# A change to a kernel

A Trainium2 kernel in Tile. Each change is traced through the code before it is run; then its result is given, and at the end why.

## The inputs

From the reference program:

~~~python
D_MODEL = 1024
BATCH = 1
SEQ = 512
DEPTH = 2
N_Q_HEADS = 8
N_KV_HEADS = 2
HEAD_DIM = 64
Q_GROUP = N_Q_HEADS // N_KV_HEADS
WINDOW = 128
BLOCK = 128
ROPE_THETA = 500000.0
ROT_DIM = HEAD_DIM // 4
ATTN_WIDTH = N_Q_HEADS * HEAD_DIM
KV_WIDTH = N_KV_HEADS * HEAD_DIM
NEG_INF = -1e30
CONV_WIDTH = D_MODEL // 2
CONV_K = 3
SSM_WIDTH = D_MODEL // 2
SSM_GROUP = 16
SSM_GROUPS = SSM_WIDTH // SSM_GROUP
SSM_STATE = 64
DT_MIN = 1e-3
DT_MAX = 1e-1
N_BRANCH = 3
GATE_WIDTH = N_BRANCH * D_MODEL
FFN_HIDDEN = -(-8 * D_MODEL // (3 * 256)) * 256
NORM_EPS = 1e-6
IN_SIZES = (ATTN_WIDTH, KV_WIDTH, KV_WIDTH, CONV_WIDTH, CONV_WIDTH, CONV_WIDTH, SSM_WIDTH, GATE_WIDTH)
IN_COLS = sum(IN_SIZES)
IN_SPLITS = tuple(int(v) for v in np.cumsum(IN_SIZES)[:-1])
kernel_name = "hybrid_gated_swa_conv_s5_block"
~~~

The reference program's inputs, by name, type and shape:

~~~text
x: float32 [1, 512, 1024]
norm_mix: float32 [2, 1024]
w_in: float32 [2, 1024, 5888]
b_gate: float32 [2, 3072]
attn_sinks: float32 [2, 8]
w_attn_o: float32 [2, 512, 1024]
conv_w: float32 [2, 3, 512]
w_conv_o: float32 [2, 512, 1024]
ssm_a_re: float32 [2, 32, 64]
ssm_a_im: float32 [2, 32, 64]
ssm_b_re: float32 [2, 32, 64, 16]
ssm_b_im: float32 [2, 32, 64, 16]
ssm_c_re: float32 [2, 32, 16, 64]
ssm_c_im: float32 [2, 32, 16, 64]
ssm_d: float32 [2, 512]
ssm_log_dt: float32 [2, 32]
w_ssm_glu: float32 [2, 512, 512]
w_ssm_o: float32 [2, 512, 1024]
w_mix_o: float32 [2, 1024, 1024]
norm_ffn: float32 [2, 1024]
w_ffn_in: float32 [2, 1024, 5632]
w_ffn_out: float32 [2, 2816, 1024]
norm_final: float32 [1024]
~~~

## The kernel

This version passes the check below. Parts that the changes do not touch are left out, as marked.

~~~python
from contextlib import ExitStack
import numpy as np
import concourse.bass as bass
import concourse.tile as tile
from concourse import mybir
from concourse._compat import with_exitstack
F32 = mybir.dt.float32
F32R = mybir.dt.float32r
I32 = mybir.dt.int32
AF = mybir.ActivationFunctionType
ALU = mybir.AluOpType
PSUM = bass.MemoryType.PSUM
P = 128
D = 1024
S = 512
DEPTH = 2
KT = D // P
NH = 8
NKV = 2
HD = 64
NB = S // P
ROT = 16
HALF = ROT // 2
THETA = 500000.0
CW = 512
GRP = 16
NSTATE = 64
TJ = 4
NCK = S // TJ
FFN = 2816
EPS = 1e-6
SSM_AT = [
    (1, 2, 13, 15, 18, 22, 31),
    (14, 15, 17, 19, 22, 26, 32),
    (18, 19, 22, 24, 27, 30, 33),
    (23, 24, 27, 29, 31, 34, 35),
]
TAB_AT = [(0, 3), (20, 21)]
ATT_AT, ATT_LAG = (0, 1, 3, 5, 7), 4
FGROUPS = [(0, 6), (6, 12), (12, 18), (18, 22)]
NPLAIN = 6
FIRST = 2
NF = FFN // P
HS = S // 2
OFF_K, OFF_V, OFF_CB, OFF_CC, OFF_CX, OFF_U, OFF_G = 512, 640, 768, 1280, 1792, 2304, 2816
V_NM, V_NF, V_BG, V_CW, V_SD, V_SK, V_LEN = 0, 8, 16, 40, 52, 56, 64
V_FIN = DEPTH * V_LEN
V_ALL = V_FIN + 8
@with_exitstack
def hybrid_kernel(ctx, tc, xin, wst, wsp, vec, ssp, ssb, sbt, cst, out):
    nc = tc.nc
    V, A, T = nc.vector, nc.scalar, nc.tensor
    cp = ctx.enter_context(tc.tile_pool(name="cp", bufs=1))
    wp = ctx.enter_context(tc.tile_pool(name="wp", bufs=3))
    up = ctx.enter_context(tc.tile_pool(name="up", bufs=1))
    sp = ctx.enter_context(tc.tile_pool(name="sp", bufs=2))
    ps = ctx.enter_context(tc.tile_pool(name="ps", bufs=1, space=PSUM))
    dr = ctx.enter_context(tc.tile_pool(name="dr", bufs=1, space=bass.MemoryType.DRAM))
    NU2 = 58
    NHI, NLO, NRAW, NPART = 5, 5, 2, 5
    AHEAD, FETCHED = 48, 2
    def u2(shape, dt=F32, name="u2"):
        return up.tile(shape, dt, tag="u2", bufs=NU2, name=name)
    def mmps(shape, name):
        return ps.tile(shape, F32, tag="mm", bufs=4, name=name)
    def auxps(shape, name):
        return ps.tile(shape, F32, tag="aux", bufs=4, name=name)
    def small(shape, name, dt=F32, bufs=2):
        return sp.tile(shape, dt, tag=name, bufs=bufs, name=name)
    vecs = cp.tile([P, V_ALL], F32, name="vecs")
    csts = cp.tile([P, 4 * P + NB * ROT + 2 * GRP], F32, name="csts")
# ... lines 72 to 75 left out
    ones = cp.tile([P, P], F32, name="ones")
    nc.gpsimd.memset(ones, 1.0)
    A.activation(small([P, 1], "warm"), ones[:, 0:1], AF.Square)
    pwarm = mmps([P, P], "pwarm")
    for _ in range(9):
        T.matmul(pwarm, ones, ones, start=True, stop=True)
    items = []
    def plan(*sizes):
        for n in sizes:
            items.append((plan.chunks, n))
            plan.chunks += 1
    plan.chunks = 0
    pairs = 0
    for l in range(DEPTH):
        plan(*[1024] * 22)
        for b in range(3):
            plan(*([1024] * KT + [S] * 12 if b == 2 else [1024] * 2 + [S, 1024] * 6 + [S] * 2))
        plan(*[1024] * KT)
        for f0, f1 in FGROUPS:
            for f in range(f0, f1):
                if f < NPLAIN:
                    plan(1024, 1024)
                else:
                    items.append((pairs, None))
                    pairs += 1
            per = 8 // (f1 - f0)
            plan(*[per * (f1 - f0) * P] * (8 // per))
    plan(1024)
    ready = []
    loaded = [0]
    raws = []
    def wraw(name, dt=F32):
        return wp.tile([P, 1024], dt, tag="part", bufs=NPART, name=name)
    def whi(name="whi", dt=F32R):
        return wp.tile([P, 1024], dt, tag="whi", bufs=NHI, name=name)
    def wlo(name="wlo", dt=F32R):
        return wp.tile([P, 1024], dt, tag="wlo", bufs=NLO, name=name)
    def fetch_chunk(queue=nc.sync, parts=1):
        i, n = items[loaded[0]]
        loaded[0] += 1
        if n is None:
            r1, r2, h4 = wraw("r1"), wraw("r2"), u2([P, S], F32R, "h4")
            nc.gpsimd.dma_start(r2, wsp[i, :, 1024:2048])
            nc.gpsimd.dma_start(h4, wsp[i, :, 2048 : 2048 + S])
            nc.gpsimd.dma_start(r2, wsp[i, :, 2048:3072], accum_op=ALU.add)
            nc.gpsimd.dma_start(r1, wsp[i, :, 0:1024])
            raws.append((i, r1, r2, h4))
            return None
        raw = wp.tile([P, 1024], F32, tag="raw", bufs=NRAW, name="raw")
        n //= parts
        cuts = [slice(j * n, (j + 1) * n) for j in range(parts)]
        for c in cuts:
            dma = queue.dma_start(raw[:, c], wst[i, :, c])
        raws.append((raw, cuts))
        return dma
    def lo_of(lo, raw, hi):
        V.tensor_tensor(out=lo, in0=raw, in1=hi.bitcast(F32), op=ALU.subtract)
        return lo
    def rest_of(lo, hi, src):
        A.activation(lo, hi.bitcast(F32), AF.Copy, scale=-1.0)
        nc.gpsimd.dma_start(lo, src, accum_op=ALU.add)
        return lo
    fetched = [0]
    def item_steps():
        if not raws:
            fetch_chunk()
        got = raws.pop(0)
        while sum(1 + (len(x) > 3) for x in raws) < fetched[0] and loaded[0] < len(items):
            fetch_chunk()
        if len(got) == 2:
            raw, cuts = got
            hi, lo = whi(), wlo()
            for c in cuts:
                A.copy(hi[:, c], raw[:, c])
                yield
                lo_of(lo[:, c], raw[:, c], hi[:, c])
                yield
            ready.append((cuts[-1].stop * 3 // P, (hi, lo)))
            return
        i, r1, r2, h4 = got
        a, b = slice(0, S), slice(S, 2 * S)
        p4 = (h4, rest_of(u2([P, S], F32R, "l4"), h4, wsp[i, :, 2048 : 2048 + S]))
        yield
        h1 = whi("h1")
        A.copy(h1, r1)
        r3 = wraw("r3")
        V.tensor_tensor(out=r3[:, a], in0=r2[:, a], in1=r1[:, a], op=ALU.add)
        yield
        V.tensor_tensor(out=r3[:, b], in0=r3[:, a], in1=r1[:, b], op=ALU.add)
        yield
        h2 = whi("h2")
        A.copy(h2, r2)
        p1 = (h1, lo_of(wlo("l1"), r1, h1))
        yield
        h3 = whi("h3")
        A.copy(h3, r3)
        p2 = (h2, lo_of(wlo("l2"), r2, h2))
        yield
        p3 = (h3, lo_of(wlo("l3"), r3, h3))
        part = lambda p, c: (p[0][:, c], p[1][:, c])
        ready.append((44,
            dict(a11=part(p1, a), a12=part(p1, b), s1=part(p2, a), s3=part(p2, b),
                 s2=part(p3, a), s4=part(p3, b), a22=part(p4, a))
        ))
        yield
    def load_chunk():
        for _ in item_steps():
            pass
    feeding = []
    def feed(steps=1000):
        while steps and sum(n for n, _ in ready) < AHEAD and (feeding or raws or loaded[0] < len(items)):
            if not feeding:
                feeding.append(item_steps())
            if next(feeding[0], "end") == "end":
                feeding.pop()
            steps -= 1
    def take():
        while not ready:
            feed(1)
        return ready.pop(0)[1]
    def chunk():
        w = take()
        feed()
        return w
    def mm3(o, w, x, start, stop, more=False):
        (wh, wl), (xh, xl) = w, x
        for i, (a, b) in enumerate(((wh, xh), (wh, xl), (wl, xh))):
            T.matmul(o, a, b, start=start and i == 0, stop=stop and i == 2, skip_group_check=more)
    def gemm(o, w, kcols, xs):
        n = len(xs)
        for k in range(n):
            c = kcols(k)
            mm3(o, (w[0][:, c], w[1][:, c]), xs[k], k == 0, k == n - 1)
    def split(src, scale, shape=(P, S), hi=None, lo=None, on_v=False):
        if hi is None:
            hi, lo = u2(list(shape), F32R, "hi"), u2(list(shape), F32R, "lo")
        if scale is None:
            A.copy(hi, src)
            V.tensor_tensor(out=lo, in0=src, in1=hi.bitcast(F32), op=ALU.subtract)
        else:
            if on_v:
                V.tensor_scalar(out=hi, in0=src, scalar1=scale, scalar2=None, op0=ALU.mult)
            else:
                A.activation(hi, src, AF.Copy, scale=scale)
            V.scalar_tensor_tensor(
                out=lo, in0=src, scalar=scale, in1=hi.bitcast(F32), op0=ALU.mult, op1=ALU.subtract
            )
        return hi, lo
    def norm_accumulate(x, ssum, n=S):
        sq = u2([P, n], F32, "sq")
        A.activation(sq, x, AF.Square)
        if ssum is None:
            return sq
        V.tensor_tensor(out=ssum, in0=ssum, in1=sq, op=ALU.add)
        return ssum
    def norm_steps(ssum, got, n=NB, bank=auxps):
        pm = bank([P, n], "pm")
        parts = ssum if isinstance(ssum, list) else [ssum]
        for i in range(n):
            for j, part in enumerate(parts):
                T.matmul(
                    pm[:, i : i + 1], part[:, i * P : (i + 1) * P], ones[:, 0:1],
                    start=j == 0, stop=j == len(parts) - 1,
                )
        ms = small([P, n], "n_ms")
        V.tensor_scalar(out=ms, in0=pm, scalar1=1.0 / D, scalar2=EPS, op0=ALU.mult, op1=ALU.add)
        half = small([P, n], "n_half", I32)
        V.tensor_scalar(out=half, in0=ms.bitcast(I32), scalar1=1, scalar2=None, op0=ALU.logical_shift_right)
        y0 = small([P, n], "n_y0", I32)
        V.tensor_scalar(out=y0, in0=half, scalar1=-1.0, scalar2=float(0x5F3759DF), op0=ALU.mult, op1=ALU.add)
        hs = small([P, n], "n_hs")
        V.tensor_scalar(out=hs, in0=ms, scalar1=-0.5, scalar2=None, op0=ALU.mult)
# ... lines 248 to 261 left out
    def broadcast_of(pr, want_r2=False):
        rb = u2([P, S], F32, "rb")
        A.copy(rb, pr)
        r2 = None
        if want_r2:
            r2 = u2([P, S], F32, "r2")
            V.tensor_tensor(out=r2, in0=rb, in1=rb, op=ALU.mult)
        return rb, r2
    def vcol(l, base, i):
        return vecs[:, l * V_LEN + base + i : l * V_LEN + base + i + 1]
    def ts(out, in0, s1, s2, o0, o1=None):
        if s2 is None:
            V.tensor_scalar(out=out, in0=in0, scalar1=s1, scalar2=None, op0=o0)
        else:
            V.tensor_scalar(out=out, in0=in0, scalar1=s1, scalar2=s2, op0=o0, op1=o1)
        return out
    def tt(out, a, b, op):
        V.tensor_tensor(out=out, in0=a, in1=b, op=op)
        return out
    def stt(out, a, s, b, o0, o1):
        V.scalar_tensor_tensor(out=out, in0=a, scalar=s, in1=b, op0=o0, op1=o1)
        return out
    KC = lambda k: slice(k * P, (k + 1) * P)
    PARTS = [(g2, j) for g2 in range(2) for j in range(TJ)]
    def rows_of_part(g2, j):
        return slice((g2 * TJ + j) * GRP, (g2 * TJ + j + 1) * GRP)
# ... lines 288 to 296 left out
    first = item_steps()
# ... lines 298 to 312 left out
        pus, got = [auxps([P, S], "pu") for _ in range(4)], []
# ... lines 314 to 324 left out
    b_cs = []
    def u_evacuated(pus, norm, got):
        b_cs.append(wraw("b_c").rearrange("p (i q h) -> p i q h", i=4, q=16))
        nc.sync.dma_start(b_cs[-1], ssb[:, len(b_cs) - 1])
        next(norm)
        rb, r2 = broadcast_of(got[1], True)
# ... lines 331 to 344 left out
    def q_products(pq, ws, kks, ns):
        for kk in kks:
            for n in ns:
                for k in (2 * kk, 2 * kk + 1):
                    c = slice((k % 2) * S, (k % 2) * S + S)
                    mm3(
                        pq[n], [xg[k][i][:, n * P : (n + 1) * P] for i in range(2)],
                        [ws[kk][i][:, c] for i in range(2)], k == 0, k == KT - 1,
                    )
    def first_products(ssum):
        u = u_products(ssum)
        pq, ws = [mmps([P, S], "pqb") for _ in range(NB - 1)], [chunk()]
        q_products(pq, ws, [0], range(NB - 1))
        u = u_evacuated(*u)
        ws.append(chunk())
        q_products(pq, ws, [1], range(NB - 1))
        pq.append(mmps([P, S], "pqb"))
        q_products(pq, ws, [0, 1], [NB - 1])
        return u + ((pq, ws),)
# ... lines 364 to 367 left out
    uts, rcol, rb, r2, qprod = first_products(ssum)
    NQ = 16
    LQ = DEPTH * NQ
    sspt = cp.tile([P, 3, LQ], F32, name="sspt")
    with tc.issue_after(third.ins):
        nc.sync.dma_start(sspt, ssp)
    hb = cp.tile([P, DEPTH, 24], F32, name="hb")
    sink8 = cp.tile([P, DEPTH, NH], F32, name="sink8")
# ... lines 376 to 379 left out
    def tiny(dt=F32, shape=(P, LQ)):
        _n[0] += 1
        return cp.tile(list(shape), dt, name=f"ssm_c{_n[0]}")
    def tmp(dt=F32, shape=(P, LQ)):
        return sp.tile(list(shape), dt, tag="ssm_tmp", bufs=8, name="ssm_tmp")
    MAGIC = 12582912.0
    def round_of(x, factor):
        k = tmp()
        ts(k, x, factor, MAGIC, ALU.mult, ALU.add)
        k2 = tmp()
        ts(k2, k, MAGIC, None, ALU.subtract)
        return k2
    def exp_of(x0):
# ... lines 393 to 402 left out
        ei = sp.tile([P, LQ], I32, tag="ssm_ei", bufs=1, name="ssm_ei")
# ... lines 404 to 416 left out
        h2 = tt(tmp(), h, h, ALU.mult)
# ... lines 418 to 420 left out
        def poly(n0):
            cs = [(-1) ** i / fact[2 * i + n0] for i in range(7)]
            p = ts(tmp(), h2, cs[6], None, ALU.mult)
            for i in range(5, 0, -1):
                p = stt(tmp(), p, cs[i], h2, ALU.add, ALU.mult)
            return p, cs[0]
# ... lines 427 to 431 left out
    def double_angle(c, s):
        s2 = stt(tiny(), s, 2.0, c, ALU.mult, ALU.mult)
        t = tt(tmp(), s, s, ALU.mult)
        c2 = ts(tiny(), t, -2.0, 1.0, ALU.mult, ALU.add)
        return c2, s2
# ... lines 437 to 440 left out
    pw = cp.tile([P, 2, TJ + 1, LQ], F32, name="pw")
# ... lines 442 to 445 left out
    for lo_, hi_, by in ((2, 3, 1), (3, 5, 2)):
# ... lines 447 to 450 left out
        t1 = sp.tile([P, 4, LQ], F32, tag="pw_t1", bufs=1, name="pw_t1")
        t2 = sp.tile([P, 4, LQ], F32, tag="pw_t2", bufs=1, name="pw_t2")
# ... lines 453 to 467 left out
    t2 = tt(tmp(), nim, a_im, ALU.mult)
# ... lines 469 to 471 left out
    t2 = tt(tmp(), nre, a_im, ALU.mult)
# ... lines 473 to 476 left out
    for _ in range(2):
        cph, sph = double_angle(cph, sph)
        r4 = tt(tiny(), r4, r4, ALU.mult)
    pf = cp.tile([P, 2, TJ, LQ], F32, name="pf")
    fb = [f.unsqueeze(1).to_broadcast([P, TJ, LQ]) for f in (f_re, f_im)]
    p1 = [pw[:, i, 1 : TJ + 1] for i in range(2)]
    t1 = sp.tile([P, TJ, LQ], F32, tag="pw_t1", bufs=1, name="pw_t1")
    t2 = sp.tile([P, TJ, LQ], F32, tag="pw_t2", bufs=1, name="pw_t2")
# ... lines 485 to 493 left out
    pfs = cp.tile([P, 2, P], F32, name="pfs")
    A.copy(pfs, pft)
    pfd = dr.tile([TJ, DEPTH, NQ, 2, 2, NSTATE], F32, name="pfd")
    nc.sync.dma_start(pfd.rearrange("j l q i g s -> (j l q) (i g s)"), pfs.rearrange("p i n -> p (i n)"))
    bd = cp.tile([P, 2, NQ, 2, GRP], F32, name="bd")
    nc.gpsimd.memset(bd, 0.0)
    kpad = cp.tile([P, 2, 2 * TJ - 1, GRP], F32, name="kpad")
    nc.gpsimd.memset(kpad, 0.0)
    def cplx(o_re, o_im, a, b, t1, t2):
        tt(t1, a[0], b[0], ALU.mult)
        tt(t2, a[1], b[1], ALU.mult)
        tt(o_re, t1, t2, ALU.subtract)
        tt(t1, a[0], b[1], ALU.mult)
        tt(t2, a[1], b[0], ALU.mult)
        tt(o_im, t1, t2, ALU.add)
    def cplx_apart(o, a, b, shape, neg_im=False):
        t = u2([P, 2] + shape[1:], F32, "apt")
        t1, t2 = t[:, 0], t[:, 1]
# ... lines 512 to 522 left out
    def ssm_params(l, store):
        qs = slice(l * NQ, (l + 1) * NQ)
        b_c = b_cs[l]
        fb = [f[:, qs].unsqueeze(2).to_broadcast([P, NQ, GRP]) for f in (f_re, f_im)]
        cplx_apart([bd[:, 0], bd[:, 1]], [b_c[:, 0], b_c[:, 1]], fb, [P, NQ, GRP])
        store.append(b_c)
    def ssm_tables(l, half, store):
        nq = NQ // 2
        qs = slice(l * NQ + half * nq, l * NQ + (half + 1) * nq)
# ... lines 532 to 552 left out
    def ssm_octet(l, o, ut, store, yso):
# ... lines 554 to 563 left out
        shape = [P, 4, TJ, GRP]
        apart = [P, 4, 2, TJ, GRP]
        flat = lambda x, q: x[:, q].rearrange("p g j h -> p (g j h)")
        def powers(j0):
            return [
                pw[:, i, j0 : j0 + TJ, q0 : q0 + 4].rearrange("p j q -> p q j").unsqueeze(3).to_broadcast(shape)
                for i in range(2)
            ]
# ... lines 572 to 590 left out
        kd = dr.tile([2, GRP, 4, 2, (2 * TJ - 1) * GRP], F32, tag="kd", bufs=2, name="kd")
# ... lines 592 to 608 left out
        s4 = lambda name: u2([P, 4, NCK], F32, name)
        rt, w, t1, t2 = s4("s_r"), s4("s_w"), s4("s_t"), s4("s_t")
# ... lines 611 to 621 left out
        xs = [s4("s_x"), s4("s_x")]
        cplx(xs[0], xs[1], z, tcs, t1, t2)
        yield
        py = auxps([P, 4, NCK], "py")
# ... lines 626 to 641 left out
        A.activation(y2, y2, AF.Tanh, scale=float(np.sqrt(2.0 / np.pi)))
# ... lines 643 to 665 left out
        h1, h2 = t_[:, :, 0:HALF], t_[:, :, HALF:ROT]
# ... lines 667 to 673 left out
    def q_rows(n, pq):
        q = u2([P, NH, HD], F32, "qr")
        A.activation(q, pq.rearrange("p (h d) -> p h d", d=HD), AF.Copy, scale=rcol[:, n : n + 1])
        return turn(q, n, NH)
    def kv_rows(n, pkv, vs):
        k_ = u2([P, 2 * NKV, HD], F32, "kr")
        r = rcol[:, n : n + 1]
        kin = pkv[:, 0:P].rearrange("p (h d) -> p h d", d=HD)
        for dup in range(2):
            A.activation(k_.rearrange("p (h two) d -> p h two d", two=2)[:, :, dup], kin, AF.Copy, scale=r)
        A.activation(vs[:, n], pkv[:, P : 2 * P], AF.Copy, scale=r)
        return turn(k_, n, 2 * NKV)
    def attention(l, n, qkf, vs, kt, ot):
# ... lines 687 to 695 left out
        split(pk, None, hi=kt[0][:, :, ko], lo=kt[1][:, :, ko])
# ... lines 697 to 699 left out
        def scores(k):
# ... lines 701 to 733 left out
            return st
        def turned(st):
            pts = []
            for kb in range(1 if n == 0 else 2):
                pT = auxps([P, 4, P], "pT")
                for h in range(4):
                    T.transpose(pT[:, h], st[h // 2][:, h % 2, kb * P : (kb + 1) * P], ident)
                pt = u2([P, 4, P], F32, "pt")
                A.copy(pt, pT)
                pts.append(pt)
            return pts
        def values(k, pts):
            po = auxps([P, 2, P], "po")
            for kb, pt in enumerate(pts):
                v = vs[:, n if kb == n % 2 else n - 1, k * HD : (k + 1) * HD]
                for par in range(2):
                    T.matmul(
                        po[64 * par : 64 * par + 64], v, pt[:, 2 * par : 2 * par + 2],
                        start=kb == 0, stop=kb == len(pts) - 1,
                    )
            for j in range(2):
                split(po[:, j], None, hi=ot[2 * k + j][0][:, toks], lo=ot[2 * k + j][1][:, toks])
# ... lines 756 to 765 left out
    for l in range(DEPTH):
# ... lines 767 to 770 left out
        def aside():
            for g in list(side):
                if next(g, "end") == "end":
                    side.remove(g)
        def run(units):
            for _ in units:
                aside()
# ... lines 778 to 788 left out
        blocks = []
# ... lines 790 to 798 left out
        def attention_layer():
            for t in range(3 * ATT_LAG + ATT_AT[-1] + 1):
                for n in range(NB):
                    if t - ATT_LAG * n in ATT_AT:
                        next(blocks[n])
                yield
        cv = []
        def conv_units():
            for m in range(4):
# ... lines 808 to 823 left out
                tt(y, y, rb, ALU.mult)
                cv.append(split(y, None))
                yield
        merged = [None] * KT
        mg = [None] * KT
        def gate(b, m):
            pg = mmps([P, S], "pg")
            gemm(pg, chunk(), KC, xg)
            g = u2([P, S], F32, "g")
            tt(g, pg, rb, ALU.mult)
            A.activation(g, g, AF.Tanh, scale=0.5, bias=hb[:, l, b * 8 + m : b * 8 + m + 1])
            return g
        def project(b, m, op, g):
            py = mmps([P, S], "py")
            gemm(py, chunk(), KC, op)
            if merged[m] is None:
                merged[m] = u2([P, S], F32, "merged")
                stt(merged[m], g, 1.0, py, ALU.add, ALU.mult)
                return
            gv, pv = g, py
            if b == 2:
                gv = g.rearrange("p (c j) -> p c j", j=TJ)
                pv = py.rearrange("p (j c) -> p c j", j=TJ)
            stt(gv, gv, 1.0, pv, ALU.add, ALU.mult)
            tt(merged[m], merged[m], g, ALU.add)
            if b == 2:
                mg[m] = split(merged[m], 0.5)
        def branch_units(b, op):
            before = None
            for m in range(KT + 1):
                g = gate(b, m) if m < KT else None
                if before is not None:
                    project(b, m - 1, op, before)
                    yield
                before = g
        g2 = []
        def gate_units():
            for m in range(KT):
                g2.append(gate(2, m))
                yield
# ... lines 864 to 871 left out
        for m in range(4):
# ... lines 873 to 875 left out
            A.activation(sg, pz, AF.Tanh, scale=0.5)
            stt(sg, sg, 1.0, yso[m][0], ALU.add, ALU.mult)
            gl.append(split(sg, 0.25))
        for m in range(KT):
            project(2, m, gl, g2[m])
        xres, xg2, ssum = [], [], None
        for m in range(KT):
            w = chunk()
            px = mmps([P, S], "px")
            gemm(px, w, lambda k: slice(k * P, (k + 1) * P), mg)
            xo = u2([P, S], F32, "xres")
            nc.sync.dma_start(xo, (xin if l == 0 else xspill)[:, m])
            tt(xo, xo, px, ALU.add)
            xres.append(xo)
            xg2.append(split(xo, vcol(l, V_NF, m)))
            ssum = norm_accumulate(xo, ssum)
        rs_ = []
        norm2 = norm_steps(ssum, rs_)
        last_layer = l == DEPTH - 1
        if not last_layer:
            xspill = dr.tile([P, KT, S], F32, name="xspill")
        xg, ssum = [], None
        ops = []
        def halves_steps():
            for j in range(KT // 2):
                h1, h2 = u2([P, S], F32, "h1"), u2([P, S], F32, "h2")
                for h, k in ((h1, j), (h2, j + KT // 2)):
                    stt(h, xres[k], vcol(l, V_NF, k), rb2, ALU.mult, ALU.mult)
                yield
                b11, b12, b21, b22 = h1[:, :HS], h1[:, HS:], h2[:, :HS], h2[:, HS:]
                t12, t34 = u2([P, 2, HS], F32, "t12"), u2([P, 2, HS], F32, "t34")
                tt(t12[:, 0], b11, b12, ALU.subtract)
                stt(t12[:, 1], t12[:, 0], -1.0, b22, ALU.mult, ALU.subtract)
                tt(t34[:, 0], b22, b12, ALU.subtract)
                stt(t34[:, 1], t12[:, 1], -1.0, b21, ALU.mult, ALU.subtract)
                yield
                first = u2([P, 2, HS], F32R, "b11")
                A.copy(first[:, 0], b11)
                tt(first[:, 1], b11, first[:, 0].bitcast(F32), ALU.subtract)
                parts = []
                for t in (h2.rearrange("p (a c) -> p a c", a=2), t12, t34):
                    hi, lo = split(t, None, shape=(P, 2, HS))
                    parts += [(hi[:, i], lo[:, i]) for i in range(2)]
                    yield
                b21_, b22_, t1, t2, t3, t4 = parts
                ops.append(dict(b11=(first[:, 0], first[:, 1]), b21=b21_, b22=b22_, t1=t1, t2=t2, t3=t3, t4=t4))
                yield
        def hidden(ga, ub, hid):
            tt(ga, ga, ub, ALU.mult)
            hid.append(split(ga, None))
        def plain_tile(f, hid):
            pg, pu = mmps([P, S], "pfg"), mmps([P, S], "pfu")
            for p_ in (pg, pu):
                w = chunk()
                gemm(p_, w, KC, xg2)
                if f == 0:
                    next(norm2)
                yield
            if f == 0:
                nonlocal_rb.append(broadcast_of(rs_[1])[0])
            r = nonlocal_rb[0]
            ga, ub = u2([P, S], F32, "ga"), u2([P, S], F32, "ub")
            tt(ga, pg, r, ALU.mult)
            A.activation(ga, ga, AF.Silu)
            tt(ub, pu, r, ALU.mult)
            hidden(ga, ub, hid)
            yield
        def pair_tile(hid, beside):
            w = take()
            pb, pc, pd = mmps([P, HS], "pb"), mmps([P, HS], "pc"), auxps([P, 2, HS], "pd")
            ga, ub = u2([P, 2, HS], F32, "ga"), u2([P, 2, HS], F32, "ub")
            def product(o, a, b, start=True):
                n = len(ops)
                for k in range(n):
                    c = KC(k)
                    mm3(o, (w[a][0][:, c], w[a][1][:, c]), ops[k][b], start and k == 0, k == n - 1, more=not start)
                for g in list(beside):
                    if next(g, "end") == "end":
                        beside.remove(g)
                feed(2)
            product(pb, "a11", "b11")
            A.copy(ga[:, 0], pb)
            product(pd[:, 0], "a12", "b21")
            product(pd[:, 1], "s1", "t1")
            A.copy(ub[:, 1], pd[:, 1])
            product(pb, "s2", "t2", start=False)
            A.copy(ga[:, 1], pb)
            product(pc, "a22", "t4")
            A.copy(ub[:, 0], pc)
            product(pd[:, 1], "s4", "b22", start=False)
            product(pb, "s3", "t3", start=False)
            def evacuated():
                flat = lambda x: x.rearrange("p a c -> p (a c)")
                tt(ga, ga, pd, ALU.add)
                A.activation(ga, ga, AF.Silu)
                yield
                stt(ub, pb.unsqueeze(1).to_broadcast([P, 2, HS]), -1.0, ub, ALU.mult, ALU.subtract)
                yield
                hidden(flat(ga), flat(ub), hid)
                yield
            return evacuated()
        nonlocal_rb = []
        beside = []
        for gi, (f0, f1) in enumerate(FGROUPS):
            hid = []
            for f in range(f0, f1):
                if f < NPLAIN:
                    for _ in plain_tile(f, hid):
                        if f == 0 and nonlocal_rb:
                            rb2 = nonlocal_rb[0]
                            prep = halves_steps()
                        elif f > 0:
                            for _ in range(2):
                                next(prep, None)
                    continue
                if f == NPLAIN:
                    for _ in prep:
                        pass
                ev = pair_tile(hid, beside)
                for g in beside:
                    for _ in g:
                        pass
                beside = [ev]
            for g in beside:
                for _ in g:
                    pass
            beside = []
            nk = f1 - f0
            last = gi == len(FGROUPS) - 1
            per = 8 // nk
            wos = []
            begun = {}
            def ffn_products(m, toks, ks):
                if ks.start == 0:
                    begun[m] = mmps([P, toks.stop - toks.start], "pfo")
                j, w = m % per * nk, wos[m // per]
                for k in ks:
                    c = KC(j + k)
                    mm3(begun[m], (w[0][:, c], w[1][:, c]), [v[:, toks] for v in hid[k]], k == 0, k == nk - 1)
            def ffn_out(m, toks, ssum):
                if m not in begun:
                    ffn_products(m, toks, range(nk))
                px = begun.pop(m)
                xm = xres[m][:, toks]
                tt(xm, xm, px, ALU.add)
                if not last:
                    return None
                if not last_layer:
                    nc.sync.dma_start(xspill[:, m], xm)
                    xg.append(split(xm, vcol(l + 1, V_NM, m)))
                if last_layer and toks.start and m == 0:
                    return [ssum, norm_accumulate(xm, None, toks.stop - toks.start)]
                return norm_accumulate(xm, ssum, toks.stop - toks.start)
            if not (last and last_layer):
                for ks in (range(nk - 1), range(nk - 1, nk)):
                    for m in range(FIRST):
                        if ks.start == 0 and m % per == 0:
                            wos.append(chunk())
                        ffn_products(m, slice(0, S), ks)
                for m in range(KT):
                    if m >= FIRST and m % per == 0:
                        wos.append(chunk())
                    ssum = ffn_out(m, slice(0, S), ssum)
                continue
            halves = [slice(0, S // 2), slice(S // 2, S)]
            rs_ = [[], []]
            for m in range(KT):
                if m % per == 0:
                    wos.append(chunk())
                ssum = ffn_out(m, halves[0], ssum)
            def outputs(toks, r, on_v):
                pr = r[1]
                rb = u2([P, S // 2], F32, "rbo")
                A.copy(rb, pr)
                for m in list(range(2 * on_v, KT, 2)) + list(range(0, 2 * on_v, 2)):
                    y = u2([P, 2, S // 2], F32, "yout")
                    for j in range(2):
                        g = vecs[:, V_FIN + m + j : V_FIN + m + j + 1]
                        if m < 2 * on_v:
                            stt(y[:, j], xres[m + j][:, toks], g, pr, ALU.mult, ALU.mult)
                        else:
                            A.activation(y[:, j], xres[m + j][:, toks], AF.Copy, scale=g)
                            nc.gpsimd.tensor_tensor(out=y[:, j], in0=y[:, j], in1=rb, op=ALU.mult)
                    nc.sync.dma_start(out[:, m : m + 2, toks], y)
            norm0 = norm_steps(ssum, rs_[0], NB // 2)
            ssum = None
            for m in range(KT - 1, -1, -1):
                if m == per - 1:
                    wos[0] = chunk()
                ssum = ffn_out(m, halves[1], ssum)
# ... lines 1066 to 1068 left out
            for _ in norm_steps(ssum, rs_[1], NB // 2):
                pass
            outputs(halves[1], rs_[1], 3)
def _perm():
    o = np.arange(4)[:, None, None]
    h = np.arange(GRP)[None, :, None]
    g = np.arange(8)[None, None, :]
    return ((8 * o + g) * GRP + h).reshape(-1)
def _pkc(w, c0, c1):
    k = w.shape[0] // P
    return w[:, c0:c1].reshape(k, P, c1 - c0).transpose(1, 0, 2).reshape(P, -1)
def _tiles(i, l, f):
    w = i["w_ffn_in"][l]
    return [_pkc(w, c + f * P, c + (f + 1) * P) for c in (0, FFN)]
def _pairs(i):
    st = np.zeros((DEPTH * (NF - NPLAIN), P, 3072), np.float32)
    for n in range(st.shape[0]):
        g, u = _tiles(i, n // (NF - NPLAIN), NPLAIN + n % (NF - NPLAIN))
        (a11, a12), (a21, a22) = ((w[:, :S], w[:, S:]) for w in (g, u))
        st[n] = np.concatenate([a11, a12, a21, a11, a22, a21], 1)
    return st
def _weights(i):
    pm = _perm()
    chunks = []
    for l in range(DEPTH):
        w = i["w_in"][l]
        wu = w[:, OFF_U : OFF_U + CW][:, pm]
        for kk in range(4):
            chunks.append(_pkc(wu[kk * 256 : (kk + 1) * 256], 0, CW))
        for kk in range(4):
            chunks.append(_pkc(w[kk * 256 : (kk + 1) * 256], 0, 512))
        for kk in range(2):
            chunks.append(_pkc(w[kk * 512 : (kk + 1) * 512], OFF_K, OFF_K + 256))
        for m in range(4):
            for off in (OFF_CC, OFF_CX, OFF_CB):
                chunks.append(_pkc(w, off + m * P, off + (m + 1) * P))
        wg = i["w_ssm_glu"][l][pm][:, pm]
        outs = {0: i["w_attn_o"][l], 1: i["w_conv_o"][l], 2: i["w_ssm_o"][l][pm]}
        for b in (1, 0, 2):
            gates = [_pkc(w, OFF_G + b * D + m * P, OFF_G + b * D + (m + 1) * P) for m in range(KT)]
            outp = [_pkc(outs[b], m * P, (m + 1) * P) for m in range(KT)]
            if b == 2:
                chunks += gates + [_pkc(wg, m * P, (m + 1) * P) for m in range(4)] + outp
            else:
                chunks.append(gates[0])
                for m in range(KT - 1):
                    chunks += [gates[m + 1], outp[m]]
                chunks.append(outp[KT - 1])
        for m in range(KT):
            chunks.append(_pkc(i["w_mix_o"][l], m * P, (m + 1) * P))
        fo = i["w_ffn_out"][l]
        for f0, f1 in FGROUPS:
            for f in range(f0, min(f1, NPLAIN)):
                chunks += _tiles(i, l, f)
            rows = fo[f0 * P : f1 * P]
            per = 8 // (f1 - f0)
            for m in range(0, KT, per):
                chunks.append(np.concatenate([_pkc(rows, (m + j) * P, (m + j + 1) * P) for j in range(per)], 1))
    chunks.append(chunks[-4])
    st = np.zeros((len(chunks), P, 1024), np.float32)
    for n, c in enumerate(chunks):
        st[n, :, : c.shape[1]] = c
    return st
def _layout(i):
    a = {}
    a["xin"] = np.ascontiguousarray(i["x"][0].T.reshape(KT, P, S).transpose(1, 0, 2))
    a["wst"] = _weights(i)
    a["wsp"] = _pairs(i)
    pm = _perm()
    vec = np.zeros((P, V_ALL), np.float32)
    for l in range(DEPTH):
        b = l * V_LEN
        vec[:, b + V_NM : b + V_NM + 8] = i["norm_mix"][l].reshape(KT, P).T
        vec[:, b + V_NF : b + V_NF + 8] = i["norm_ffn"][l].reshape(KT, P).T
        vec[:, b + V_BG : b + V_BG + 24] = i["b_gate"][l].reshape(24, P).T
        vec[:, b + V_CW : b + V_CW + 12] = i["conv_w"][l].reshape(12, P).T
        vec[:, b + V_SD : b + V_SD + 4] = i["ssm_d"][l].reshape(4, P).T
        vec[:, b + V_SK : b + V_SK + 8] = i["attn_sinks"][l].reshape(NKV, 2, 2).transpose(0, 2, 1).reshape(1, NH)
    vec[:, V_FIN:] = i["norm_final"].reshape(KT, P).T
    a["vec"] = vec
    ssp = np.zeros((P, 3, DEPTH * 16), np.float32)
    for n, name in enumerate(("ssm_a_re", "ssm_a_im")):
        ssp[:, n] = i[name].reshape(DEPTH, 16, 2, NSTATE).transpose(2, 3, 0, 1).reshape(P, -1)
    ld = np.repeat(i["ssm_log_dt"].reshape(DEPTH, 16, 2, 1), NSTATE, axis=3)
    ssp[:, 2] = ld.transpose(2, 3, 0, 1).reshape(P, -1)
    a["ssp"] = ssp
    ssb = np.zeros((P, DEPTH, 4, 16, GRP), np.float32)
    for n, name in enumerate(("ssm_b_re", "ssm_b_im")):
        ssb[:, :, n] = i[name].reshape(DEPTH, 16, 2, NSTATE, GRP).transpose(2, 3, 0, 1, 4).reshape(P, DEPTH, 16, GRP)
    for n, name in enumerate(("ssm_c_re", "ssm_c_im")):
        ssb[:, :, 2 + n] = i[name].reshape(DEPTH, 16, 2, GRP, NSTATE).transpose(2, 4, 0, 1, 3).reshape(P, DEPTH, 16, GRP)
    a["ssb"] = ssb
    sbt = np.zeros((2, TJ, GRP, DEPTH, 2, 16, NSTATE), np.float32)
    for n, name in enumerate(("ssm_b_re", "ssm_b_im")):
        sbt[:, :, :, :, n] = i[name].reshape(DEPTH, 16, 2, NSTATE, GRP).transpose(2, 4, 0, 1, 3)[:, None]
    a["sbt"] = sbt.reshape(P, DEPTH, 2, 16, NSTATE)
    q = np.arange(P)[:, None]
    kj = np.arange(P)[None, :]
    own, before = (np.where(ok, 0.0, -8e30).astype(np.float32) for ok in (kj <= q, kj > q))
    mask = np.concatenate([own, before, own], 1)
    inv = (np.float32(THETA) ** (-np.arange(0, ROT, 2, dtype=np.float32) / np.float32(ROT))).astype(np.float32)
    ang = (np.arange(S, dtype=np.float32)[:, None] * inv[None, :]).astype(np.float64)
    rope = np.stack([np.cos(ang), np.sin(ang)], 1).astype(np.float32)
    rope = rope.reshape(NB, P, 2, HALF).transpose(1, 0, 2, 3).reshape(P, -1)
    same = np.tile(np.eye(2 * GRP, dtype=np.float32), (4, 1))
    a["cst"] = np.concatenate([mask, np.eye(P, dtype=np.float32), rope, same], 1)
    return a
def kernel(**inputs):
    import concourse.bacc as bacc
    from concourse.bass_utils import run_bass_kernel_spmd
    arrays = _layout({k: np.asarray(v) for k, v in inputs.items()})
    nc = bacc.Bacc("TRN2", target_bir_lowering=False, num_devices=1)
    args = [
        nc.dram_tensor(n, arrays[n].shape, F32, kind="ExternalInput").ap()
        for n in ("xin", "wst", "wsp", "vec", "ssp", "ssb", "sbt", "cst")
    ]
    args.append(nc.dram_tensor("out", (P, KT, S), F32, kind="ExternalOutput").ap())
# ... lines 1186 to 1188 left out
    o = r.results[0]["out"]
    return np.ascontiguousarray(o.transpose(1, 0, 2).reshape(D, S).T)[None]
~~~

## The check

Each version is built for the chip and then run in the instruction-level simulator with its race detector on. The run must end, and the outputs must be finite and agree with the reference within bounds. A version can fail by a data race, a semaphore race, a deadlock, NaN or inf, wrong values, a read of memory that it has not written, or a refusal by the build. The simulator fills memory that was never written with NaN and refuses most reads of bytes that still belong to an earlier tile. Tile gives a tile its slot at its first write; tiles of one tag take their slots in the order in which the code first writes them, while other ready work may be reordered; a deadlock over slots is found when the kernel is built.

## Change 1, to the kernel above

~~~diff
--- before.py
+++ after.py
@@ -46,6 +46,20 @@
 V_NM, V_NF, V_BG, V_CW, V_SD, V_SK, V_LEN = 0, 8, 16, 40, 52, 56, 64
 V_FIN = DEPTH * V_LEN
 V_ALL = V_FIN + 8
+def by_halves(f0):
+    return 0 < f0 < FGROUPS[-1][0]
+def ffn_order():
+    due = None
+    for f0, f1 in FGROUPS:
+        for f in range(f0, f1):
+            yield "plain" if f < NPLAIN else "pair", f, f + 1
+            if due:
+                yield "out pairs", *due
+                due = None
+        if by_halves(f0):
+            due = f0, f1
+        else:
+            yield "out", f0, f1
 @with_exitstack
 def hybrid_kernel(ctx, tc, xin, wst, wsp, vec, ssp, ssb, sbt, cst, out):
     nc = tc.nc
@@ -91,15 +105,18 @@
         for b in range(3):
             plan(*([1024] * KT + [S] * 12 if b == 2 else [1024] * 2 + [S, 1024] * 6 + [S] * 2))
         plan(*[1024] * KT)
-        for f0, f1 in FGROUPS:
-            for f in range(f0, f1):
-                if f < NPLAIN:
-                    plan(1024, 1024)
-                else:
-                    items.append((pairs, None))
+        for what, f0, f1 in ffn_order():
+            nk = f1 - f0
+            if what == "plain":
+                plan(1024, 1024)
+            elif what == "out":
+                per = 8 // nk
+                plan(*[per * nk * P] * (8 // per))
+            else:
+                half = S if what == "pair" else nk // 2 * P
+                for _ in range(1 if what == "pair" else KT // 2):
+                    items.append((pairs, None, half))
                     pairs += 1
-            per = 8 // (f1 - f0)
-            plan(*[per * (f1 - f0) * P] * (8 // per))
     plan(1024)
     ready = []
     loaded = [0]
@@ -111,15 +128,16 @@
     def wlo(name="wlo", dt=F32R):
         return wp.tile([P, 1024], dt, tag="wlo", bufs=NLO, name=name)
     def fetch_chunk(queue=nc.sync, parts=1):
-        i, n = items[loaded[0]]
+        i, n, *half = items[loaded[0]]
         loaded[0] += 1
         if n is None:
             r1, r2, h4 = wraw("r1"), wraw("r2"), u2([P, S], F32R, "h4")
-            nc.gpsimd.dma_start(r2, wsp[i, :, 1024:2048])
-            nc.gpsimd.dma_start(h4, wsp[i, :, 2048 : 2048 + S])
-            nc.gpsimd.dma_start(r2, wsp[i, :, 2048:3072], accum_op=ALU.add)
-            nc.gpsimd.dma_start(r1, wsp[i, :, 0:1024])
-            raws.append((i, r1, r2, h4))
+            n = half[0]
+            nc.gpsimd.dma_start(r2[:, : 2 * n], wsp[i, :, 1024 : 1024 + 2 * n])
+            nc.gpsimd.dma_start(h4[:, :n], wsp[i, :, 2048 : 2048 + n])
+            nc.gpsimd.dma_start(r2[:, : 2 * n], wsp[i, :, 2048 : 2048 + 2 * n], accum_op=ALU.add)
+            nc.gpsimd.dma_start(r1[:, : 2 * n], wsp[i, :, 0 : 2 * n])
+            raws.append((i, n, r1, r2, h4))
             return None
         raw = wp.tile([P, 1024], F32, tag="raw", bufs=NRAW, name="raw")
         n //= parts
@@ -152,30 +170,32 @@
                 yield
             ready.append((cuts[-1].stop * 3 // P, (hi, lo)))
             return
-        i, r1, r2, h4 = got
-        a, b = slice(0, S), slice(S, 2 * S)
-        p4 = (h4, rest_of(u2([P, S], F32R, "l4"), h4, wsp[i, :, 2048 : 2048 + S]))
+        i, n, r1, r2, h4 = got
+        a, b, ab = slice(0, n), slice(n, 2 * n), slice(0, 2 * n)
+        l4 = u2([P, S], F32R, "l4")
+        rest_of(l4[:, a], h4[:, a], wsp[i, :, 2048 : 2048 + n])
         yield
         h1 = whi("h1")
-        A.copy(h1, r1)
+        A.copy(h1[:, ab], r1[:, ab])
         r3 = wraw("r3")
         V.tensor_tensor(out=r3[:, a], in0=r2[:, a], in1=r1[:, a], op=ALU.add)
         yield
         V.tensor_tensor(out=r3[:, b], in0=r3[:, a], in1=r1[:, b], op=ALU.add)
         yield
-        h2 = whi("h2")
-        A.copy(h2, r2)
-        p1 = (h1, lo_of(wlo("l1"), r1, h1))
-        yield
-        h3 = whi("h3")
-        A.copy(h3, r3)
-        p2 = (h2, lo_of(wlo("l2"), r2, h2))
-        yield
-        p3 = (h3, lo_of(wlo("l3"), r3, h3))
-        part = lambda p, c: (p[0][:, c], p[1][:, c])
-        ready.append((44,
-            dict(a11=part(p1, a), a12=part(p1, b), s1=part(p2, a), s3=part(p2, b),
-                 s2=part(p3, a), s4=part(p3, b), a22=part(p4, a))
+        h2, l1 = whi("h2"), wlo("l1")
+        A.copy(h2[:, ab], r2[:, ab])
+        lo_of(l1[:, ab], r1[:, ab], h1[:, ab])
+        yield
+        h3, l2 = whi("h3"), wlo("l2")
+        A.copy(h3[:, ab], r3[:, ab])
+        lo_of(l2[:, ab], r2[:, ab], h2[:, ab])
+        yield
+        l3 = wlo("l3")
+        lo_of(l3[:, ab], r3[:, ab], h3[:, ab])
+        part = lambda h, l, c: (h[:, c], l[:, c])
+        ready.append((7 * n // P * 3 // 2,
+            dict(a11=part(h1, l1, a), a12=part(h1, l1, b), s1=part(h2, l2, a), s3=part(h2, l2, b),
+                 s2=part(h3, l3, a), s4=part(h3, l3, b), a22=part(h4, l4, a))
         ))
         yield
     def load_chunk():
@@ -896,30 +916,32 @@
             xspill = dr.tile([P, KT, S], F32, name="xspill")
         xg, ssum = [], None
         ops = []
+        def operands(h1, h2, ops):
+            b11, b12, b21, b22 = h1[:, :HS], h1[:, HS:], h2[:, :HS], h2[:, HS:]
+            t12, t34 = u2([P, 2, HS], F32, "t12"), u2([P, 2, HS], F32, "t34")
+            tt(t12[:, 0], b11, b12, ALU.subtract)
+            stt(t12[:, 1], t12[:, 0], -1.0, b22, ALU.mult, ALU.subtract)
+            tt(t34[:, 0], b22, b12, ALU.subtract)
+            stt(t34[:, 1], t12[:, 1], -1.0, b21, ALU.mult, ALU.subtract)
+            yield
+            first = u2([P, 2, HS], F32R, "b11")
+            A.copy(first[:, 0], b11)
+            tt(first[:, 1], b11, first[:, 0].bitcast(F32), ALU.subtract)
+            parts = []
+            for t in (h2.rearrange("p (a c) -> p a c", a=2), t12, t34):
+                hi, lo = split(t, None, shape=(P, 2, HS))
+                parts += [(hi[:, i], lo[:, i]) for i in range(2)]
+                yield
+            b21_, b22_, t1, t2, t3, t4 = parts
+            ops.append(dict(b11=(first[:, 0], first[:, 1]), b21=b21_, b22=b22_, t1=t1, t2=t2, t3=t3, t4=t4))
+            yield
         def halves_steps():
             for j in range(KT // 2):
                 h1, h2 = u2([P, S], F32, "h1"), u2([P, S], F32, "h2")
                 for h, k in ((h1, j), (h2, j + KT // 2)):
                     stt(h, xres[k], vcol(l, V_NF, k), rb2, ALU.mult, ALU.mult)
                 yield
-                b11, b12, b21, b22 = h1[:, :HS], h1[:, HS:], h2[:, :HS], h2[:, HS:]
-                t12, t34 = u2([P, 2, HS], F32, "t12"), u2([P, 2, HS], F32, "t34")
-                tt(t12[:, 0], b11, b12, ALU.subtract)
-                stt(t12[:, 1], t12[:, 0], -1.0, b22, ALU.mult, ALU.subtract)
-                tt(t34[:, 0], b22, b12, ALU.subtract)
-                stt(t34[:, 1], t12[:, 1], -1.0, b21, ALU.mult, ALU.subtract)
-                yield
-                first = u2([P, 2, HS], F32R, "b11")
-                A.copy(first[:, 0], b11)
-                tt(first[:, 1], b11, first[:, 0].bitcast(F32), ALU.subtract)
-                parts = []
-                for t in (h2.rearrange("p (a c) -> p a c", a=2), t12, t34):
-                    hi, lo = split(t, None, shape=(P, 2, HS))
-                    parts += [(hi[:, i], lo[:, i]) for i in range(2)]
-                    yield
-                b21_, b22_, t1, t2, t3, t4 = parts
-                ops.append(dict(b11=(first[:, 0], first[:, 1]), b21=b21_, b22=b22_, t1=t1, t2=t2, t3=t3, t4=t4))
-                yield
+                yield from operands(h1, h2, ops)
         def hidden(ga, ub, hid):
             tt(ga, ga, ub, ALU.mult)
             hid.append(split(ga, None))
@@ -940,7 +962,8 @@
             tt(ub, pu, r, ALU.mult)
             hidden(ga, ub, hid)
             yield
-        def pair_tile(hid, beside):
+        flat = lambda x: x.rearrange("p a c -> p (a c)")
+        def seven_products(ops, beside):
             w = take()
             pb, pc, pd = mmps([P, HS], "pb"), mmps([P, HS], "pc"), auxps([P, 2, HS], "pd")
             ga, ub = u2([P, 2, HS], F32, "ga"), u2([P, 2, HS], F32, "ub")
@@ -964,20 +987,58 @@
             A.copy(ub[:, 0], pc)
             product(pd[:, 1], "s4", "b22", start=False)
             product(pb, "s3", "t3", start=False)
+            for g in beside:
+                for _ in g:
+                    pass
+            return ga, ub, pd, pb.unsqueeze(1).to_broadcast([P, 2, HS])
+        def pair_tile(made, beside):
+            ga, ub, pd, pb = seven_products(ops, beside)
             def evacuated():
-                flat = lambda x: x.rearrange("p a c -> p (a c)")
                 tt(ga, ga, pd, ALU.add)
                 A.activation(ga, ga, AF.Silu)
                 yield
-                stt(ub, pb.unsqueeze(1).to_broadcast([P, 2, HS]), -1.0, ub, ALU.mult, ALU.subtract)
-                yield
-                hidden(flat(ga), flat(ub), hid)
-                yield
-            return evacuated()
+                stt(ub, pb, -1.0, ub, ALU.mult, ALU.subtract)
+                yield
+                yield from made(flat(ga), flat(ub))
+            return [evacuated()]
+        def out_pairs(ops, beside):
+            xs = []
+            def fetch_x(m):
+                xs.append([u2([P, S], F32, "xs") for _ in range(2)])
+                for j in range(2):
+                    nc.sync.dma_start(xs[-1][j], xkept[:, m + j])
+            def evacuated(m, x, ga, ub, pd, pb):
+                tt(ga, ga, pd, ALU.add)
+                tt(x[0], x[0], flat(ga), ALU.add)
+                nc.sync.dma_start(xkept[:, m], x[0])
+                yield
+                stt(ub, pb, -1.0, ub, ALU.mult, ALU.subtract)
+                tt(x[1], x[1], flat(ub), ALU.add)
+                nc.sync.dma_start(xkept[:, m + 1], x[1])
+                yield
+            fetch_x(0)
+            for m in range(0, KT, 2):
+                if m + 2 < KT:
+                    fetch_x(m + 2)
+                got = seven_products(ops, beside)
+                beside = [evacuated(m, xs.pop(0), *got)]
+            return beside
+        xkept = dr.tile([P, KT, S], F32, name=f"xkept{l}")
         nonlocal_rb = []
-        beside = []
+        beside, due = [], []
         for gi, (f0, f1) in enumerate(FGROUPS):
-            hid = []
+            hid, hops, waiting = [], [], []
+            def made(ga, ub, f0=f0, f1=f1, hid=hid, hops=hops, waiting=waiting):
+                if not by_halves(f0):
+                    hidden(ga, ub, hid)
+                    yield
+                    return
+                tt(ga, ga, ub, ALU.mult)
+                yield
+                if len(waiting) + len(hops) < (f1 - f0) // 2:
+                    waiting.append(ga)
+                else:
+                    yield from operands(waiting.pop(0), ga, hops)
             for f in range(f0, f1):
                 if f < NPLAIN:
                     for _ in plain_tile(f, hid):
@@ -991,15 +1052,20 @@
                 if f == NPLAIN:
                     for _ in prep:
                         pass
-                ev = pair_tile(hid, beside)
-                for g in beside:
-                    for _ in g:
-                        pass
-                beside = [ev]
+                beside = pair_tile(made, beside)
+                if due:
+                    beside = out_pairs(due.pop(), beside)
+            if by_halves(f0):
+                due.append(hops)
+                continue
             for g in beside:
                 for _ in g:
                     pass
             beside = []
+            if f0 > 0:
+                xres = [u2([P, S], F32, "xres") for _ in range(KT)]
+                for m in range(KT):
+                    nc.sync.dma_start(xres[m], xkept[:, m])
             nk = f1 - f0
             last = gi == len(FGROUPS) - 1
             per = 8 // nk
@@ -1019,6 +1085,7 @@
                 xm = xres[m][:, toks]
                 tt(xm, xm, px, ALU.add)
                 if not last:
+                    nc.sync.dma_start(xkept[:, m], xm)
                     return None
                 if not last_layer:
                     nc.sync.dma_start(xspill[:, m], xm)
@@ -1081,12 +1148,21 @@
     w = i["w_ffn_in"][l]
     return [_pkc(w, c + f * P, c + (f + 1) * P) for c in (0, FFN)]
 def _pairs(i):
-    st = np.zeros((DEPTH * (NF - NPLAIN), P, 3072), np.float32)
-    for n in range(st.shape[0]):
-        g, u = _tiles(i, n // (NF - NPLAIN), NPLAIN + n % (NF - NPLAIN))
-        (a11, a12), (a21, a22) = ((w[:, :S], w[:, S:]) for w in (g, u))
-        st[n] = np.concatenate([a11, a12, a21, a11, a22, a21], 1)
-    return st
+    pairs = []
+    for l in range(DEPTH):
+        for what, f0, f1 in ffn_order():
+            if what == "pair":
+                pairs.append(_tiles(i, l, f0))
+            elif what == "out pairs":
+                rows = i["w_ffn_out"][l][f0 * P : f1 * P]
+                pairs += [[_pkc(rows, (m + j) * P, (m + j + 1) * P) for j in range(2)] for m in range(0, KT, 2)]
+    st = np.zeros((len(pairs), P, 3, 1024), np.float32)
+    for o, pair in zip(st, pairs):
+        n = pair[0].shape[1] // 2
+        (a11, a12), (a21, a22) = ((w[:, :n], w[:, n:]) for w in pair)
+        for j, blocks in enumerate(((a11, a12), (a21, a11), (a22, a21))):
+            o[:, j, : 2 * n] = np.concatenate(blocks, 1)
+    return st.reshape(len(pairs), P, -1)
 def _weights(i):
     pm = _perm()
     chunks = []
@@ -1120,6 +1196,8 @@
         for f0, f1 in FGROUPS:
             for f in range(f0, min(f1, NPLAIN)):
                 chunks += _tiles(i, l, f)
+            if by_halves(f0):
+                continue
             rows = fo[f0 * P : f1 * P]
             per = 8 // (f1 - f0)
             for m in range(0, KT, per):
~~~

### Trace

1. The hunks, in order.
- `by_halves`, `ffn_order`: groups f0=6 and f0=12 postpone their output products until after the next group's first tile.
- Plan: `items` gains 4 pair items of half 384 per postponed group, and those groups' plain out chunks go.
- `fetch_chunk`, `item_steps`: r1, r2, r3, h1..h3, l1..l3, h4 and l4 are cut to n or 2n columns. The cost becomes `7*n//P*3//2`. Tags part (5), whi (5), wlo (5), u2 (58).
- `operands` is lifted out of `halves_steps`.
- `seven_products`, `pair_tile`, `out_pairs`: new u2 tiles xs and a DRAM tile `xkept{l}`. PSUM tags mm (4) and aux (4).
- Group loop: `made`, `due`, and xres reloaded from xkept when `f0 > 0`.
- `ffn_out` stores xm to xkept when not last.
- Host: `_pairs` uses three 1024-wide slots and `_weights` skips the halved groups.

2. Do the plan and the device take items in the same order?
- `by_halves` is true for 6 and 12, false for 0 and 18.
- `ffn_order` gives: plain 0..5; out(0,6), which is 8 chunks of 768; pair 6..11; pair 12; out pairs(6,12) x4; pair 13..17; pair 18; out pairs(12,18) x4; pair 19..21; out(18,22), which is 4 chunks of 1024.
- The device runs `pair_tile` at f=12, then `due.pop()` and `out_pairs` with four `take()` calls. The same happens at f=18.
- `_pairs` yields 24 items a layer, as does the plan. `chunks[-4]` is still the first out chunk of the last group. The orders agree.

3. Do the offsets hold at n=384?
- Slot 0 is (a11,a12), slot 1 is (a21,a11), slot 2 is (a22,a21).
- r1 reads 0:768. r2 reads 1024:1792 and adds 2048:2816, giving (a21+a22, a11+a21). h4 reads 2048:2432, which is a22.
- Every later read is cut to a, b or ab. `KC(k)` for k<3 ends at column 384, so no unwritten column is read.
- `len(x) > 3` and `len(got) == 2` still separate a 5-tuple from a 2-tuple.

4. Is hops full before its products? Trips of `made` for group 6:
- f=6,7,8: the sums are 0,1,2, below 3, so ga waits.
- f=9: waiting 3, hops 0, so operands(6,9). f=10: waiting 2, hops 1, sum 3, so (7,10). The drain at the end of each `seven_products` finishes one generator before the next begins. f=11 gives (8,11).
- The f=11 generator is drained inside `pair_tile` at f=12, before `out_pairs`, so n=3.
- a11 holds rows 6..8 and a12 rows 9..11 for tile m, which matches h1 and h2.

5. Algebra, with P1=a11·b11.
- ga0 = P1 + a12·b21, the output of tile m for the first token half.
- ga1 + pd1 = P1 + s2·t2 + s1·t1 + s4·b22. This identity does not depend on n, and b11..t4 are built by the same lines.
- `flat(ga)` goes to x[0] (tile m) and `flat(ub)` to x[1] (tile m+1), where `_pairs` puts j=1 as (a21,a22). The FFN output is linear, so adding it to x is right.

6. Who writes xkept before it is read?
- Group 0's `ffn_out` stores all 8 tiles with toks 0:512.
- `out_pairs` reads m, m+1 and writes the same two. `fetch_x(m+2)` touches other tiles.
- The last `evacuated(6)` of the f=12 call is drained in f=13, before the f=18 fetches. That of f=18 is drained in f=19, before the reload.
- The Trainium skill, "DMA: Bandwidth & Descriptors", warns that a shared queue does not order a DMA read after a DMA write. The order comes from xkept being a pool tile whose dependencies Tile tracks.
- `halves_steps` reads the old xres. Trips: the generator is advanced 6 times per plain tile f≥1, and it has 7 yields per j. Its last `stt` on xres comes at step 22, before f=5 ends and before `ffn_out` adds in place.

7. PSUM.
- Each `seven_products` allocates pb, pc (mm) and pd (aux). The pending evacuation holds one pb and one pd, so at most 3 mm and 2 aux are live.
- `product(pd[:, 1], "s1", "t1")` starts a group in the bank of pd0, whose group is already finished. The Trainium skill, "PSUM — Partial Sum Buffer", says the start clears bits and not data, so pd0 survives. s4 then adds onto bits that s1 set.

8. Do the u2 slots (58) suffice? A hops entry is `first` plus 3x(hi,lo), 7 tiles. The FFN-in ops hold 28 tiles and are live until f=21. rb2 and xg2 are dead after the plain tiles and prep. The old xres dies after its store.
- In `out_pairs` at f=12: ops 28 and hops 21 make 49.
- Trip m=0 writes xs(0) and xs(2), 4 tiles, making 53. The current h4 and l4 make 55, and ga and ub make 57.
- The f=12 evacuation holds ga12 and ub12. It steps once per `product`, and ub12 dies at its third step, after the third product. ga12 stays in `waiting`.
- Order of first writes: ga at product 1 gives 28+21+4+2+2+1 = 58. ub is first written after product 3, once ub12's last reader is traced, so it can reuse that slot.

9. What does the feed add on top?
- h4 is written at fetch. With FETCHED=2 one pair item sits in `raws`, and `item_steps` refills at its first step. So h4 of item m=2 is already written, and the first step of that item writes l4 and fetches h4 of m=4. That is 3 more tiles, making 61.
- Those writes are traced under `feed(2)` after product 1, since the ready sum after a `take()` is below 48.
- h4(m=2) is traced before `fetch_x`, so by product 1 the writes of the tag number 59.
- The count before `out_pairs`, checked again: ops 28, hops 21, ga12 and ub12 2, h4 and l4 of m=0 2, h4 of m=2 1, making 54. The xs make 58.
- `A.copy(ga[:, 0], pb)` needs a 59th slot.

10. Can any tile be freed first?
- ub12's readers are VectorE ops that need only the f=12 PSUM and ga12. Tile may move them early, which frees one slot, and ga takes it.
- Next in tag order comes l4(m=2), with no slot free. The remaining tiles are ops, hops, ga12, the xs, ga, h4/l4(m=0) and h4(m=2).
- h4 and l4(m=0) die after the product a22·t4, which needs only the pc bank, so TensorE could run it early and free 2 slots, for l4(m=2) and h4(m=4).
- ub(m=0) then needs one more. x[0] needs `tt(ga, ga, pd)`, which reads pd after s4. That accumulation follows `A.copy(ub[:, 1], pd[:, 1])`, the first write of ub.
- So ub waits on a slot, and every live tile waits on ub or on later work. The setting of `fetched[0]` is in left-out lines; the count takes it as FETCHED=2.

11. Weighing. Order, offsets, algebra, xkept and PSUM close. The u2 demand in the first `out_pairs` exceeds 58 by a thin margin: it is one slot short after the early releases, and later trips hold up to 6 xs. The forecast is a slot cycle found at build.

Verdict before the run: it deadlocks (chance of passing: 36 in 100).

### Result

The version deadlocked.

~~~text
DeadlockException: Deadlock detected!
Tile ph_s_8662 (needed by I-8665, InstTensorScalarPtr from kernel.py::302) is waiting for a slot of tag 'ph_s' (without tag= or offset=, a tile's tag is its name) of pool 'sp' (bufs=2); all of that tag's slots are held by ph_s_8634, ph_s_8648.
Tile ph_c_8663 (needed by I-8667, InstTensorScalarPtr from kernel.py::296) is waiting for a slot of tag 'ph_c' (without tag= or offset=, a tile's tag is its name) of pool 'sp' (bufs=2); all of that tag's slots are held by ph_c_8635, ph_c_8649.
Tile raw_7896 (needed by I-7897, InstDMACopy from kernel.py::146) is waiting for a slot of tag 'raw' (without tag= or offset=, a tile's tag is its name) of pool 'wp' (bufs=2); all of that tag's slots are held by raw_7776, raw_7778.
Tile pb_6323 (needed by I-6328, InstMatmult from kernel.py::223) is waiting for a slot of tag 'mm' of pool 'ps' (bufs=4); all of that tag's slots are held by pb_6111, pb_6216, pc_6112, pc_6217.
Tile ub_6115 (needed by I-6171, InstTensorCopy from kernel.py::983) is waiting for a slot of tag 'u2' of pool 'up' (bufs=58); all of that tag's slots are held by b11_4545, b11_4642, b11_4739, b11_4836, b11_5777, b11_5920, b11_6063, ga_5963, ga_6114, h4_5981, h4_6129, hi_4548, hi_4552, hi_4566, hi_4645, hi_4649, hi_4663, hi_4742, hi_4746, hi_4760, hi_4839, hi_4843, hi_4857, hi_5780, hi_5797, hi_5813, hi_5923, hi_5940, hi_5956, hi_6066, hi_6083, hi_6099, l4_6134, lo_4549, lo_4553, lo_4567, lo_4646, lo_4650, lo_4664, lo_4743, lo_4747, lo_4761, lo_4840, lo_4844, lo_4858, lo_5781, lo_5798, lo_5814, [cut]
Tile h3_6167 (needed by I-6169, InstTensorCopy from kernel.py::190) is waiting for a slot of tag 'whi' of pool 'wp' (bufs=5); all of that tag's slots are held by h1_6148, h2_6021, h2_6163, h3_5882, h3_6025.
Tile r3_6258 (needed by I-6259, InstTensorTensor from kernel.py::181) is waiting for a slot of tag 'part' of pool 'wp' (bufs=5); all of that tag's slots are held by r1_6127, r1_6233, r2_6128, r2_6234, r3_6150.
[cut]
~~~

## Trying a fix

Steps 8 to 10 found this. Tag 'u2' (58) is full and `ub_6115` needs one more. Among the printed holders, `ga_5963` fits ga12, beside `ga_6114`, `h4_5981`, `h4_6129` and `l4_6134`; the cut end likely hides four xs. Loading x only at its evacuation removes those four.

~~~diff
--- before.py
+++ after.py
@@ -1003,24 +1003,19 @@
             return [evacuated()]
         def out_pairs(ops, beside):
-            xs = []
-            def fetch_x(m):
-                xs.append([u2([P, S], F32, "xs") for _ in range(2)])
-                for j in range(2):
-                    nc.sync.dma_start(xs[-1][j], xkept[:, m + j])
-            def evacuated(m, x, ga, ub, pd, pb):
+            def add_to_x(m, y):
+                x = u2([P, S], F32, "xs")
+                nc.sync.dma_start(x, xkept[:, m])
+                tt(x, x, flat(y), ALU.add)
+                nc.sync.dma_start(xkept[:, m], x)
+            def evacuated(m, ga, ub, pd, pb):
                 tt(ga, ga, pd, ALU.add)
-                tt(x[0], x[0], flat(ga), ALU.add)
-                nc.sync.dma_start(xkept[:, m], x[0])
+                add_to_x(m, ga)
                 yield
                 stt(ub, pb, -1.0, ub, ALU.mult, ALU.subtract)
-                tt(x[1], x[1], flat(ub), ALU.add)
-                nc.sync.dma_start(xkept[:, m + 1], x[1])
-                yield
-            fetch_x(0)
+                add_to_x(m + 1, ub)
+                yield
             for m in range(0, KT, 2):
-                if m + 2 < KT:
-                    fetch_x(m + 2)
                 got = seven_products(ops, beside)
-                beside = [evacuated(m, xs.pop(0), *got)]
+                beside = [evacuated(m, *got)]
             return beside
         xkept = dr.tile([P, KT, S], F32, name=f"xkept{l}")
~~~

At the first out pair the demand of 59 falls by the four xs to 55. One x at a time comes after `ub` of its own pair and is freed by its own add and store, so it closes no cycle. At f=18 the hid pair replaces ga12, giving about 57 of 58 if the a22 products still run early. The risks are that thin margin and faults hidden so far, wrong values among them. No space is added. Chance of passing: 77 in 100.

The patched version passed the check.

The run bears out that `u2` could not hold the `xs` beside the rest, though it does not check each number of the count: with x loaded at its evacuation the build orders every tile and the values agree, though nothing ran on a chip. It cures the fault for the check by lowering the demand on `u2`. It gives up the overlap of `fetch_x(m + 2)` with the products of trip m; the halves, `hops` and `xkept` stay. The 57 of 58 forecast for f=18 was not measured, and that the cut hid four xs stays likely.

## Why change 1 failed

The build's message gives the rule: a tile waits until a slot of its tag is free. It becomes a deadlock when every holder's last use lies behind the waiting tile's first write, here through the order of s4 after `A.copy(ub[:, 1], pd[:, 1])`. In the passing kernel there were no `hops` or `xs`, and `ffn_out` ran before the next group began.

On a chip. The build stops while the instructions are being ordered, so no program exists and nothing reaches a chip.

The trace in hindsight. The forecast was right. Step 10 decided it: ub has no slot and s4 waits behind its copy.

- Step 9, "making 54": the count is 56. After `take()` an item of cost 31 stays in `ready`, below `AHEAD` 48, so h4 and l4 of m=2 and h4 of m=4 are already written.
- Step 10, "for l4(m=2) and h4(m=4)": the holders are likely l4 and h4 of m=4 and h4 of m=6. The total is still 58. The order is also wrong: `feed(2)` stands inside `product`, ahead of `A.copy(ga[:, 0], pb)`, so h4 of m=6 and l4 of m=4 are first written before ga and not after it. The end is the same, since ub comes after all three.
- Step 6, "7 yields per j" and "step 22": there are 6 yields, and the last `stt` comes at step 19.
- Step 7, "at most 3 mm": that counts in code order. The message prints four `mm` holders, pb and pc of the first two trips, since products of the second trip ran ahead.

Step 10 took `fetched[0]` as `FETCHED` from left-out lines. The two h4 holders fit that.

To carry over. When a change adds tiles to a shared pool tag, or keeps its tiles alive for longer, count that tag's live tiles at each first write, prefetched items included. Then check whether any holder can be released without the tile that waits.
